# A change to a kernel

A Trainium2 kernel in raw Bass. Each change is traced through the code before it is run; then its result is given, and at the end why.

## The inputs

From the reference program:

~~~python
D_MODEL = 1024
BATCH = 1
SEQ = 512
DEPTH = 1
CTX_LEN = 256
GRID_W = 64
RET_HEADS = 8
RET_DK = 64
RET_DV = 64
QK_WIDTH = RET_HEADS * RET_DK
RET_WIDTH = RET_HEADS * RET_DV
RET_CHUNK = 128
ROPE_PAIRS_PER_AXIS = RET_DK // 4
ROPE_BASE = 10000.0
FNET_GROUPS = 4
FNET_GROUP_DIM = 128
FNET_WIDTH = FNET_GROUPS * FNET_GROUP_DIM
MIX_WIDTH = RET_WIDTH + FNET_WIDTH
Q_OFF = 0
K_OFF = Q_OFF + QK_WIDTH
V_OFF = K_OFF + QK_WIDTH
G_OFF = V_OFF + RET_WIDTH
F_OFF = G_OFF + RET_WIDTH
IN_WIDTH = F_OFF + FNET_WIDTH
PEER_HEADS = 8
PEER_D_KEY = 256
PEER_N_KEYS = 128
PEER_N_EXPERTS = PEER_N_KEYS * PEER_N_KEYS
PEER_TOPK = 16
PEER_BLOCK = 128
N_MOD = 6
EPS = 1e-6
kernel_name = 'hybrid_retention_fnet_peer_dit_layer'
_drawn_inputs = setup_inputs
def setup_inputs(seed: int = 0) -> dict:
    key = jax.random.key(seed)
    ks = jax.random.split(key, 24)
    f32 = jnp.float32
    def nrm(k, shape, scale):
        return jax.random.normal(k, shape, f32) * scale
    def gain(k, shape):
        return 1.0 + 0.05 * jax.random.normal(k, shape, f32)
    base_decay = -(5.0 + jnp.arange(RET_HEADS, dtype=f32)) * np.float32(np.log(2.0))
    return {
        'x': nrm(ks[0], (BATCH, SEQ, D_MODEL), 1.0),
        'c': nrm(ks[1], (BATCH, D_MODEL), 1.0),
        'ctx': nrm(ks[2], (BATCH, CTX_LEN, D_MODEL), 1.0),
        'c_ctx': nrm(ks[3], (D_MODEL,), 1.0),
        'w_ada': nrm(ks[4], (DEPTH, D_MODEL, N_MOD * D_MODEL), 0.5 * D_MODEL ** -0.5),
        'b_ada': nrm(ks[5], (DEPTH, N_MOD * D_MODEL), 0.01),
        'norm_pre_mix': gain(ks[6], (DEPTH, D_MODEL)),
        'norm_post_mix': gain(ks[7], (DEPTH, D_MODEL)),
        'w_in': nrm(ks[8], (DEPTH, D_MODEL, IN_WIDTH), D_MODEL ** -0.5),
        'ret_decay_fwd': base_decay[None, :] + nrm(ks[9], (DEPTH, RET_HEADS), 0.05),
        'ret_decay_bwd': base_decay[None, :] + nrm(ks[10], (DEPTH, RET_HEADS), 0.05),
        'ret_norm_gain': gain(ks[11], (DEPTH, RET_WIDTH)),
        'w_out': nrm(ks[12], (DEPTH, MIX_WIDTH, D_MODEL), MIX_WIDTH ** -0.5),
        'norm_pre_ffn': gain(ks[13], (DEPTH, D_MODEL)),
        'norm_post_ffn': gain(ks[14], (DEPTH, D_MODEL)),
        'peer_w_query': nrm(ks[15], (DEPTH, D_MODEL, PEER_HEADS * PEER_D_KEY), D_MODEL ** -0.5),
        'peer_sub_keys_1': nrm(ks[16], (DEPTH, PEER_N_KEYS, PEER_D_KEY // 2), (PEER_D_KEY // 2) ** -0.5),
        'peer_sub_keys_2': nrm(ks[17], (DEPTH, PEER_N_KEYS, PEER_D_KEY // 2), (PEER_D_KEY // 2) ** -0.5),
        'peer_u': nrm(ks[18], (DEPTH, PEER_N_EXPERTS, D_MODEL), D_MODEL ** -0.5),
        'peer_v': nrm(ks[19], (DEPTH, PEER_N_EXPERTS, D_MODEL), D_MODEL ** -0.5),
    }
def setup_inputs(seed=0):
    import zlib
    import numpy as np
    out = dict(_drawn_inputs(seed))
    spreads = {}
    factors = {'norm_post_ffn': 3.984}
    for name, (base, spread) in spreads.items():
        noise = np.random.default_rng([zlib.crc32(name.encode()), seed]).standard_normal(out[name].shape)
        drawn = base * np.exp(spread * noise) if base else spread * noise
        out[name] = jnp.asarray(drawn.astype(out[name].dtype))
    for name, factor in factors.items():
        out[name] = (out[name] * factor).astype(out[name].dtype)
    return out
~~~

## The kernel

This version passes the check below. Parts that the changes do not touch are left out, as marked.

~~~python
from contextlib import ExitStack
import numpy as np
import concourse.bass as bass
from concourse import mybir
F32 = mybir.dt.float32
F32R = mybir.dt.float32r
U32 = mybir.dt.uint32
F16 = mybir.dt.float16
ALU = mybir.AluOpType
ACT = mybir.ActivationFunctionType
AX = mybir.AxisListType.X
P = 128
D = 1024
KC = D // P
N = 512
TB = N // P
# ... lines 17 to 19 left out
HEADS = 8
DH = 64
PAIRS = HEADS // 2
W512 = 512
GROUPS = 4
EPS = 1e-6
# ... lines 26 to 29 left out
EB = 128
MASKW = N + N - P
NEG = -3.0e38
# ... lines 33 to 38 stand in the diff
CHUNK = 64
CHUNK_STEPS = CHUNK // TOK_STEP
GRP = 4
# ... lines 42 to 58 stand in the diff
    es = ExitStack()
    with es:
        def sem(name):
            return es.enter_context(nc.semaphore(name))
        base = 16896
        K = 1024
        rA = base
        rC = rA + 32 * K
# ... lines 67 to 70 left out
        rF = rJ + 16 * K
        rG = rF + 16 * K
        rB = rG + 16 * K
        rI = rB + 16 * K
        rS = rI + 16 * K
        small_at = [rS]
        def at(name, offset, shape, dt=F32):
            return nc.alloc_sbuf_tensor_at(name, [P] + shape, dt, offset=offset)
        def small(name, shape, dt=F32):
            size = 4 * int(np.prod(shape))
            t = at(name, small_at[0], shape, dt)
            small_at[0] += -(-size // 64) * 64
            assert small_at[0] <= 229344
            return t
# ... lines 85 to 88 left out
        mask = at("mask", rA, [2, MASKW])
        q_dec = at("q_dec", rA + 7 * K, [2, 2, N])
# ... lines 91 to 100 left out
        diag = at("diag", rG + 8 * K, [2, D])
        xT = at("xT", rA + 16 * K, [KC, N])
        cxT = at("cxT", rB + 8 * K, [KC, NCTX])
        gate = at("gate", rH, [TB, W512])
        gg = at("gg", rH, [2, D])
# ... lines 106 to 112 left out
        scores = at("scores", rE, [4, TB, N])
# ... lines 114 to 127 left out
        v_sb = at("v_sb", rG, [TB, W512])
# ... lines 129 to 132 left out
        qT = at("qT", rB, [PAIRS, N])
        kT = at("kT", rB + 8 * K, [PAIRS, N])
        f_hi = at("f_hi", rI, [TB, W512], F32R)
        f_lo = at("f_lo", rI + 8 * K, [TB, W512], F32R)
        ret_hi = at("ret_hi", rI, [PAIRS, N], F32R)
        ret_lo = at("ret_lo", rI + 8 * K, [PAIRS, N], F32R)
        delta = at("delta", rF, [MASKW])
# ... lines 140 to 147 stand in the diff
        s_work = at("s_work", rB, [2, PH, KEYS])
        cand = at("cand", rB + 8 * K, [PH, TOPK, TOPK])
        eq = at("eq", rI, [PH, TOPK, TOPK])
        w_stage = at("w_stage", rF, [2, EB, CHUNK])
        grp_g = at("grp_g", rF, [BUFS, GRP, N])
        grp_w = at("grp_w", rF + 32 * K, [BUFS, N // CHUNK, GRP, CHUNK])
        fin = at("fin", rF, [TB, D])
        colp = small("colp", [C_END])
        ident = small("ident", [P])
        rope_sb = small("rope_sb", [TB, ROPE_KINDS, 32])
        csil = small("csil", [KC, 2])
# ... lines 159 to 165 stand in the diff
        dfs_lo = small("dfs_lo", [2, P], F32R)
        mod_a = small("mod_a", [KC, 2])
        mod_b = small("mod_b", [KC, 2])
# ... lines 169 to 176 stand in the diff
        ck_dec = small("ck_dec", [2, CB, HEADS])
        s_diag = small("s_diag", [2, PAIRS, P])
        iota_b = small("iota_b", [P], F16)
        iota_k = small("iota_k", [TOPK])
# ... lines 181 to 187 left out
        cp = small("cp", [PICKS], U32)
        cpa = small("cpa", [2, PICKS], U32)
        sm = small("sm", [TB * PH])
        guard = small("guard", [1])
        junk = at("junk", rJ + 4 * K, [D])
        full2 = at("full2", rI, [2, N])
        junk2 = at("junk2", rF + 12 * K, [D])
        ps = es.enter_context(nc.psum_tensor("ps", [P, 8, 512], F32))
        cols_in, ident_ld, x_in, cx_in = sem("cols_in"), sem("ident_ld"), sem("x_in"), sem("cx_in")
# ... lines 197 to 203 stand in the diff
        iotas, silu_done, lg_step = sem("iotas"), sem("silu_done"), sem("lg_step")
        ada_done, rows_out, modc_done, part_done = sem("ada_done"), sem("rows_out"), sem("modc_done"), sem("part_done")
        mod2_sum, mod2_step, diag_done, gg_sum = sem("mod2_sum"), sem("mod2_step"), sem("diag_done"), sem("gg_sum")
        xt_taken, ct_taken = sem("xt_taken"), sem("ct_taken")
        lg_act = sem("lg_act")
        mod_step = sem("mod_step")
# ... lines 210 to 217 stand in the diff
            sem("dft1_done"), sem("y_r"), sem("y_l"), sem("dft2_done"), sem("four_r"), sem("four_l"))
        ret_step, ret_act, st_done, st_taken = sem("ret_step"), sem("ret_act"), sem("st_done"), sem("st_taken")
        ckd_done, ckw_done = sem("ckd_done"), sem("ckw_done")
# ... lines 221 to 229 stand in the diff
        top_step, exp_done, soft_step = (
            sem("top_step"), sem("exp_done"), sem("soft_step"))
        ptr_done, ptr_taken = sem("ptr_done"), sem("ptr_taken")
# ... lines 233 to 263 left out
        def _(sp):
            def load_unit(n):
                if n >= RAW:
                    sp.wait_ge(split_lo, n - RAW + 1)
                sp.dma_start(unit_dst(n), unit_src(n)).then_inc(raw_in[n % RAW], 16)
            def load_part(u):
                if u == 0:
                    sp.wait_ge(tr_done, 2 * KC)
                if u >= PART_RING:
                    sp.wait_ge(part_done, u - PART_RING + 1)
# ... lines 274 to 276 left out
            for kc in range(KC):
                sp.dma_start(ada_w[kc][:], w_ada[kc * P:(kc + 1) * P, 0:2 * D]).then_inc(ada_in[kc], 16)
            for n in range(n_units):
                if upto < 4 and n >= 20:
                    return
                if n == 8:
                    sp.dma_start(dft_raw[:], dft).then_inc(dft_in, 16)
# ... lines 284 to 324 left out
            def load_group(b, buf, k):
                g0 = b - k
                sp.dma_start(grp_g[:, buf, k, :], g_dram[:, bass.ds(b * N, N)]).then_inc(grp_in[buf], 16)
# ... lines 328 to 331 left out
            def load_v(b, p, free):
                if free is not None:
                    sp.wait_ge(v_lo, free)
                else:
                    sp.wait_ge(u_lo, EB - 2 + b + 1)
                sp.dma_start(blk_raw[:, p, :], v_nat[bass.ds(b * P, P), :]).then_inc(v_in[p], 16)
            for half in range(2):
                sp.wait_ge(w_stored[half], 16 * CHUNK_STEPS * (N // CHUNK // 2))
                sp.wait_ge(g_out[half], 8 * AHEAD)
# ... lines 341 to 348 left out
            for p in range(2):
                sp.wait_ge(g_out[p], 16 * (EB // 2))
# ... lines 351 to 361 left out
            for tb in range(TB):
                sp.wait_ge(fin_step, 2 * TB + 2 * (tb + 1))
                sp.dma_start(out.rearrange("(b p) d -> p b d", p=P)[:, tb, :], fin[:, tb, :]).then_inc(out_done, 16)
            sp.wait_ge(out_done, 16 * TB)
        @block.gpsimd
        def _(pool):
            pool.iota(iota_b[:], [[1, P]], base=0, channel_multiplier=0,
                      allow_small_or_imprecise_dtypes=True).then_inc(iotas, 1)
            pool.iota(iota_k[:], [[1, TOPK]], base=0, channel_multiplier=0,
                      allow_small_or_imprecise_dtypes=True).then_inc(iotas, 1)
            pool.iota(ck_pos[:, 0, :], [[-P, CB]], base=NCTX - 1, channel_multiplier=-1,
                      allow_small_or_imprecise_dtypes=True).then_inc(iotas, 1)
            pool.iota(ck_pos[:, 1, :], [[P, CB]], base=0, channel_multiplier=1,
# ... lines 375 to 382 stand in the diff
            pool.wait_ge(dft1_done, 8)
            pool.iota(pos_rows[:, 0, :], [[1, N]], base=1, channel_multiplier=0,
                      allow_small_or_imprecise_dtypes=True).then_inc(iotas, 1)
            pool.iota(pos_rows[:, 1, :], [[-1, N]], base=N, channel_multiplier=0,
                      allow_small_or_imprecise_dtypes=True).then_inc(iotas, 1)
            if upto < 5:
                return
            def rest(b, p):
                pool.wait_ge(u_hi, b + 1)
                pool.tensor_tensor(ws_lo[p][:], blk_raw[:, p, :], ws_hi[p][:].bitcast(F32), ALU.subtract).then_inc(u_lo, 1)
# ... lines 393 to 396 left out
        def _(act):
            act.dma_start(colp[:], cols).then_inc(cols_in, 16)
            act.dma_start(xs[:], x.rearrange("(b p) d -> p b d", p=P)).then_inc(x_in, 16)
# ... lines 400 to 406 stand in the diff
            act.activation(csil[:].rearrange("p c t -> p (c t)"), colp[:, C_C:C_BADA], ACT.Silu).then_inc(silu_done, 1)
            act.activation(lgt[:, 0, :], colp[:, C_DECP:C_END], ACT.Exp).then_inc(lg_act, 1)
            act.wait_ge(lg_step, 1)
            act.activation(lgt[:, 2, :], lgt[:, 1, :], ACT.Ln).then_inc(lg_act, 1)
            def squares(srcs, to, first):
                for m, (src, bank) in enumerate(srcs):
                    if first + m:
                        act.wait_ge(sq_done, first + m)
                    act.activation(junk[:] if to is None else to, src, ACT.Square,
                                   accum_out=ss[:, bank:bank + 1]).then_inc(sq_done, 1)
# ... lines 417 to 421 left out
            act.activation(rs[:, 0:6], ss[:, 0:6], ACT.Sqrt).then_inc(rt_done, 1)
            def round_full(src, dst, m):
                act.wait_ge(full_done, m + 1)
                act.activation(dst, src, ACT.Copy).then_inc(full_hi, 1)
            for kc in range(KC):
                act.wait_ge(tr_done, 2 * kc + 1)
                act.activation(xT[:, kc, :], ps[:, 4 + 2 * kc % 4, :], ACT.Copy).then_inc(xt_taken, 1)
            act.wait_ge(ada_done, 1)
            act.activation(mod_rows[0:2, 0:D], ps[0:2, 0:2, :].rearrange("p a n -> p (a n)"),
                           ACT.Copy).then_inc(rows_out, 1)
            def round_unit(n):
                s = n
# ... lines 434 to 439 stand in the diff
            def take_piece(p):
                act.wait_ge(split_used, 4 * p + 4)
                for tb in range(TB):
                    src = ps[:, x_banks[p][tb], :]
                    dst, f = [(k_sb[:, tb, :], ACT.Copy), (v_sb[:, tb, :], ACT.Copy), (f_hi[:, tb, :], ACT.Copy),
                              (q_sb[:, tb, :], ACT.Copy), (gate[:, tb, :], ACT.Silu)][p]
                    act.activation(dst, src, f).then_inc(proj_taken, 1)
                for cb in range(CB if p < 2 else 0):
                    src = ps[:, c_banks[p][cb], :]
                    act.activation([ck_sb, cv_sb][p][:, cb, :], src, ACT.Copy,
                                   scale=[DH ** -0.5, 1.0][p]).then_inc(proj_taken, 1)
# ... lines 451 to 465 left out
            for m in range(4):
                act.activation(dft_hi[:, 2 * m:2 * m + 2, :], dft_raw[:, 2 * m:2 * m + 2, :], ACT.Copy).then_inc(dft_r, 1)
            act.wait_ge(tail_in, 32)
            act.activation(dfs_hi[:], dfs_raw[:], ACT.Copy).then_inc(dft_r, 1)
            for m in range(8):
                act.wait_ge(qk_tr, m + 1)
                act.activation((kT if m < 4 else qT)[:, m % 4, :], ps[:, m % 4, :], ACT.Copy).then_inc(qk_taken, 1)
            def round_y(g):
                for t in range(2):
# ... lines 475 to 477 left out
                    act.activation(y_hi[:, g % 2, t, :], ps[:, 2 * g + t, :], ACT.Copy).then_inc(y_r, 1)
            def round_four(g):
                act.wait_ge(dft2_done, g + 1)
                act.activation(four_hi[:, g, :], ps[:, 2 * g, :], ACT.Copy).then_inc(four_r, 1)
# ... lines 482 to 489 left out
            if upto < 3:
                return
            act.wait_ge(ckd_done, 4)
# ... lines 493 to 503 stand in the diff
                    act.wait_ge(expo_done, h + 1)
# ... lines 505 to 529 stand in the diff
                    act.wait_ge(sq_done, 6 + m)
                    act.activation(junk2[:, 0:W512], ps[:, m, :], ACT.Square,
                                   accum_out=ss[:, m:m + 1]).then_inc(sq_done, 1)
            act.wait_ge(ms_done, 3)
            act.activation(rs[:, 0:4], ss[:, 0:4], ACT.Sqrt).then_inc(rt_done, 1)
            for tb in range(TB):
                act.wait_ge(x2_step, 2 * tb + 2)
                act.wait_ge(sq_done, 14 + tb)
                act.activation(junk2[:], x2[:, tb, :], ACT.Square, accum_out=ss[:, 4 + tb:5 + tb]).then_inc(sq_done, 1)
            act.wait_ge(ms_done, 4)
            act.activation(rs[:, 4:8], ss[:, 4:8], ACT.Sqrt).then_inc(rt_done, 1)
            for m in range(KC):
                round_full(full2[:, m % 2, :], hT_hi[:, m, :], 2 * KC + m)
            def take_q(m):
# ... lines 544 to 546 left out
                act.activation(q_t[:, m % 2, :], ps[:, 6 + m % 2, :], ACT.Copy).then_inc(q_taken, 1)
# ... lines 548 to 555 left out
            def round_u(b, p, used, used_value):
                act.wait_ge(blk_in[p], b * 8 + (16 - 8 * p))
                act.wait_ge(used, used_value)
                act.activation(ws_hi[p][:], blk_raw[:, p, :], ACT.Copy).then_inc(u_hi, 1)
# ... lines 560 to 564 left out
            def take_w(q, p, half, t0):
                for r in range(2):
# ... lines 567 to 569 left out
                    act.activation(dst, src, ACT.Copy, scale=1.0 / W_SCALE).then_inc(w_evac, 1)
# ... lines 571 to 624 left out
        def _(dve):
# ... lines 626 to 676 left out
            def rest_unit(n):
                dve.wait_ge(split_hi, n + 1)
                dve.tensor_tensor(ws_lo[n % SPLIT][:], raw[:, n % RAW, :], ws_hi[n % SPLIT][:].bitcast(F32),
                                  ALU.subtract).then_inc(split_lo, 1)
# ... lines 681 to 713 left out
            def rope_all(t, kind):
                for tb in range(TB):
# ... lines 716 to 721 left out
                    if rsteps[0] >= 10:
                        dve.wait_ge(rope_step, rsteps[0] - 5)
                    elif rsteps[0]:
                        dve.wait_ge(rope_step, rsteps[0])
                    for a in range(2):
                        dve.tensor_tensor(one[:, :, a, :], src[:, :, a, :], table(0), ALU.mult).then_inc(rope_step, 1)
                        dve.tensor_tensor(two[:, :, a, :], src[:, :, 1 - a, :], table(1 + a), ALU.mult).then_inc(rope_step, 1)
                    dve.wait_ge(rope_step, rsteps[0] + 4)
                    dve.tensor_tensor(t[:, tb, :], rope_tmp[:, s, 0, :], rope_tmp[:, s, 1, :], ALU.add).then_inc(rope_step, 1)
                    rsteps[0] += 5
            add_parts(0)
            for p in range(n_proj + 1):
                for j in range(4 if 0 < p < n_proj else 0):
                    rest_unit(4 * p + j)
                    add_parts(4 * p + j - 3)
                    if p == 4 and j == 0:
                        dve.wait_ge(mod2_sum, 1)
                        dve.tensor_tensor(mod2[:].rearrange("p g c -> p (g c)"), ps[:, 4, 0:4 * KC],
                                          colp[:, C_BADA + 2 * KC:C_BADA + 6 * KC], ALU.add).then_inc(mod2_step, 1)
# ... lines 741 to 747 left out
                if p == 1:
                    dve.wait_ge(proj_taken, 6)
                    dve.wait_ge(rope_in, 16)
                    rope_all(k_sb, 3)
                if p == 3:
                    dve.wait_ge(part_done, parts)
                    for tb in range(TB):
                        dve.wait_ge(proj_taken, 12 + tb + 1)
                        dve.tensor_tensor(f_lo[:, tb, :], ps[:, x_banks[2][tb], :], f_hi[:, tb, :].bitcast(F32),
                                          ALU.subtract).then_inc(f_rest, 1)
# ... lines 758 to 768 stand in the diff
                dve.wait_ge(dft_r, m + 1)
                dve.tensor_tensor(dft_lo[:, 2 * m:2 * m + 2, :], dft_raw[:, 2 * m:2 * m + 2, :],
                                  dft_hi[:, 2 * m:2 * m + 2, :].bitcast(F32), ALU.subtract).then_inc(dft_l, 1)
            dve.wait_ge(dft_r, 5)
            dve.tensor_tensor(dfs_lo[:], dfs_raw[:], dfs_hi[:].bitcast(F32), ALU.subtract).then_inc(dft_l, 1)
            def rest_y(g):
                for t in range(2):
                    dve.wait_ge(y_r, 2 * g + t + 1)
                    dve.tensor_tensor(y_lo[:, g % 2, t, :], ps[:, 2 * g + t, :], y_hi[:, g % 2, t, :].bitcast(F32),
                                      ALU.subtract).then_inc(y_l, 1)
            def rest_four(g):
                dve.wait_ge(four_r, g + 1)
                dve.tensor_tensor(four_lo[:, g, :], ps[:, 2 * g, :], four_hi[:, g, :].bitcast(F32),
                                  ALU.subtract).then_inc(four_l, 1)
            dve.wait_ge(iotas, 6)
# ... lines 784 to 792 left out
            rest_y(3)
            rest_four(2)
# ... lines 795 to 801 stand in the diff
            dve.wait_ge(ret_act, 1)
            for d in range(2):
                for jb in range(CB):
                    dve.tensor_tensor(ck_w[:, d, jb, :].rearrange("p (h e) -> p h e", h=HEADS),
                                      ck_sb[:, jb, :].rearrange("p (h e) -> p h e", h=HEADS),
                                      ck_dec[:, d, jb, :].unsqueeze(2).broadcast_to([P, HEADS, DH]),
                                      ALU.mult).then_inc(ckw_done, 1)
            def exponent(h):
# ... lines 810 to 815 left out
                dve.scalar_tensor_tensor(expo[:], r_fwd[:], lg[:, 8 + h:9 + h], expo[:], ALU.mult,
                                         ALU.add).then_inc(expo_done, 1)
            def masked(h):
                dve.wait_ge(mask_done, h + 1)
                if h >= 4:
# ... lines 821 to 829 stand in the diff
                    if c2 >= 2:
                        dve.wait_ge(ret_done, c2 - 1)
                    dve.tensor_tensor(q_dec[:, c2 % 2, d, :], qT[:, c2, :], dec_rows[:, d, :],
# ... lines 833 to 835 left out
            for d in range(2):
                for a in range(2):
                    src = ps[64 * a:64 * a + 64, 4 + d, :].rearrange("p (c m) -> p c m", c=PAIRS)
                    dve.tensor_copy(s_diag[64 * a:64 * a + 64, d, :, 64 * a:64 * a + 64],
                                    src[:, :, 64 * a:64 * a + 64]).then_inc(st_taken, 1)
            for h in range(HEADS):
                if h + 1 < HEADS:
                    exponent(h + 1)
# ... lines 844 to 878 stand in the diff
            dve.wait_ge(ms_done, 2)
            dve.tensor_scalar(ss[:, 0:4], ss[:, 0:4], 1.0 / D, EPS, ALU.mult, ALU.add).then_inc(ms_done, 1)
            dve.wait_ge(rt_done, 2)
            dve.reciprocal(rs[:, 0:4], rs[:, 0:4]).then_inc(rs_done, 1)
            dve.wait_ge(rs_done, 2)
            dve.wait_ge(x_again, 16)
            dve.wait_ge(gg_step, 2)
            for tb in range(TB):
                for half in range(2):
# ... lines 888 to 890 left out
                    dve.scalar_tensor_tensor(out_tmp[:, half, :], ps[:, 4 * half + tb, :], rs[:, tb:tb + 1],
                                             gg[:, 0, half * 512:half * 512 + 512], ALU.mult, ALU.mult).then_inc(y_scaled, 1)
                    dve.wait_ge(y_scaled, m + 1)
                    dve.tensor_tensor(x2[:, tb, half * 512:half * 512 + 512], x2[:, tb, half * 512:half * 512 + 512],
                                      out_tmp[:, half, :], ALU.add).then_inc(x2_step, 1)
            dve.wait_ge(sq_done, 18)
            dve.tensor_scalar(ss[:, 4:8], ss[:, 4:8], 1.0 / D, EPS, ALU.mult, ALU.add).then_inc(ms_done, 1)
            dve.wait_ge(rt_done, 3)
            dve.reciprocal(rs[:, 4:8], rs[:, 4:8]).then_inc(rs_done, 1)
# ... lines 900 to 902 left out
            for m in range(KC + 1):
                if m < KC:
# ... lines 905 to 907 left out
                    dve.tensor_scalar(full2[:, m % 2, :], ps[:, 1 + m % 6, :], mod2_a[:, m:m + 1], mod2[:, 1, m:m + 1],
                                      ALU.mult, ALU.add).then_inc(full_done, 1)
# ... lines 910 to 1051 left out
        def _(pe):
            def split_mm(o, lh, ll, rh, rl, start, stop):
                pe.matmul(o, lh, rh, start=start, stop=False, skip_group_check=True)
                pe.matmul(o, lh, rl, start=False, stop=False, skip_group_check=True)
                return pe.matmul(o, ll, rh, start=False, stop=stop, skip_group_check=True)
# ... lines 1057 to 1092 left out
            def unit_k(s):
                hi = ws_hi[s % SPLIT][:].rearrange("p (c n) -> p c n", c=2)
                lo = ws_lo[s % SPLIT][:].rearrange("p (c n) -> p c n", c=2)
# ... lines 1096 to 1098 left out
            def sum_parts():
                pe.wait_ge(part_done, parts)
                pe.wait_ge(iotas, 6)
                pe.wait_ge(proj_taken, 16)
                pe.wait_ge(f_rest, TB)
# ... lines 1104 to 1108 left out
            for p in range(n_proj):
                for j in range(4):
# ... lines 1111 to 1116 left out
                    hi, lo = unit_k(s)
                    rows_of = [(hT_hi, hT_lo, tb, x_banks[p][tb]) for tb in range(TB)]
                    rows_of += [(cT_hi, cT_lo, cb, c_banks[p][cb]) for cb in range(len(c_banks[p]))]
                    for r, (th, tl, tb, bank) in enumerate(rows_of):
                        if j == 0 and bank_free[p][r]:
                            pe.wait_ge(proj_taken, bank_free[p][r])
                        if p == 4 and j == 0 and r == 0:
# ... lines 1124 to 1129 stand in the diff
            if upto < 2:
                return
            for m in range(8):
                if m == 0:
                    pe.wait_ge(rope_step, 5 * TB)
                    pe.wait_ge(proj_taken, 20)
                if m == 4:
                    pe.wait_ge(rope_step, 10 * TB)
# ... lines 1138 to 1143 left out
            def dft1(g):
                for t in range(2):
                    bank = 2 * g + t
                    if bank < 4:
                        pe.wait_ge(qk_taken, 5 + bank)
                    else:
                        pe.wait_ge(proj_taken, 24)
# ... lines 1151 to 1173 left out
            for d in range(2):
                for c2 in range(PAIRS):
                    for jb in range(CB):
                        last = pe.matmul(ps[:, 4 + d, c2 * P:(c2 + 1) * P], ck_w[:, d, jb, c2 * P:(c2 + 1) * P],
                                         cv_sb[:, jb, c2 * P:(c2 + 1) * P], start=jb == 0, stop=jb == CB - 1)
            last.then_inc(st_done, 1)
# ... lines 1180 to 1241 stand in the diff
                if m >= 6:
                    pe.wait_ge(full_done, 2 * KC + m - 5)
                for tb in range(TB):
                    last = pe.transpose(ps[:, 1 + m % 6, tb * P:(tb + 1) * P], xn2[:, tb, m * P:(m + 1) * P], ident[:])
# ... lines 1246 to 1255 left out
            for m in range(2 * PH):
# ... lines 1257 to 1260 left out
                hi = ws_hi[s % SPLIT][:].rearrange("p (c n) -> p c n", c=KC)
                lo = ws_lo[s % SPLIT][:].rearrange("p (c n) -> p c n", c=KC)
# ... lines 1263 to 1271 left out
            def products(b, p, free):
# ... lines 1273 to 1275 left out
                hi = ws_hi[p][:].rearrange("p (c n) -> p c n", c=KC)
                lo = ws_lo[p][:].rearrange("p (c n) -> p c n", c=KC)
# ... lines 1278 to 1310 left out
            def mix_experts(b, p, first=False, final=False):
                pe.wait_ge(coef_l, b + 1)
                for tb in range(TB):
                    for half in range(2):
                        tok = slice(tb * P, (tb + 1) * P)
                        col = slice(half * 512, half * 512 + 512)
# ... lines 1317 to 1327 left out
        if dbg:
            es.close()
            here = locals()
            with nc.semaphore("dbg_sem") as ds, nc.Block() as blk2:
                @blk2.sync
# ... lines 1333 to 1339 stand in the diff
                        o = nc.dram_tensor("dbg_" + name, shp, F32, kind="ExternalOutput").ap()
                        src = t[:]
                        sp.dma_start(o, src.bitcast(F32)).then_inc(ds, 16)
                        sp.wait_ge(ds, 16 * (k + 1))
def tables():
    rows = N // GRID_W
    row_ids = np.repeat(np.arange(rows, dtype=np.float32), GRID_W)
    col_ids = np.tile(np.arange(GRID_W, dtype=np.float32), rows)
# ... lines 1348 to 1353 left out
    rope = np.ascontiguousarray(kinds.reshape(TB, P, ROPE_KINDS, 32).transpose(1, 0, 2, 3))
# ... lines 1355 to 1359 left out
    small = np.stack([np.cos(a), -np.sin(a)], axis=1) / 256.0
    f = np.float32
    return rope, np.ascontiguousarray(big.astype(f)), np.ascontiguousarray(small.astype(f)), np.eye(P, dtype=f)
def layout(x, c, ctx, c_ctx, w_ada, b_ada, norm_pre_mix, norm_post_mix, w_in, ret_decay_fwd, ret_decay_bwd,
           ret_norm_gain, w_out, norm_pre_ffn, norm_post_ffn, peer_w_query, peer_sub_keys_1, peer_sub_keys_2,
           peer_u, peer_v):
    def col(a, n):
        return np.asarray(a).reshape(n, P).T
    cc = np.stack([col(c[0], KC), col(c_ctx, KC)], axis=2).reshape(P, 2 * KC)
    dec = np.stack([np.asarray(ret_decay_fwd)[0], np.asarray(ret_decay_bwd)[0]])
# ... lines 1370 to 1382 stand in the diff
    import concourse.bacc as bacc
    nc = bacc.Bacc("TRN2", target_bir_lowering=False, num_devices=1)
    args = {n: nc.dram_tensor(n, list(s), F32, kind="ExternalInput").ap() for n, s in shapes.items()}
# ... lines 1386 to 1388 left out
    build(nc, **args, out=out, g_dram=g_dram, w_dram=w_dram, upto=upto, dbg=dbg)
# ... lines 1390 to 1396 left out
~~~

## The check

Each version is built for the chip and then run in the instruction-level simulator with its race detector on. The run must end, and the outputs must be finite and agree with the reference within bounds. A version can fail by a data race, a semaphore race, a deadlock, NaN or inf, wrong values, a read of memory that it has not written, or a refusal by the build. The simulator fills memory that was never written with NaN and refuses most reads of bytes that still belong to an earlier tile. The race detector takes semaphore waits and drains, with what follows from them, as order. Queue order serves between TensorE's matmuls and transposes, except in the row-tile case below; on another engine it does not order a compute instruction's write after an earlier compute instruction's read, whatever the distance. It also counts as data races, when nothing orders them, two engines on one PSUM bank and 32-partition quadrant, reads included; two matmuls from different row tiles of one tiling mode into one bank and quadrant; and two Pool instructions in which different Q7 cores both read or both write the same 16 partitions, the cores being counted from each operand's start partition. A wait on an engine's compute instruction covers its earlier compute instructions. Most reads of SBUF or PSUM bytes last written under another tensor's name are refused, padding included.

## Change 1, to the kernel above

~~~diff
--- before.py
+++ after.py
@@ -33,6 +33,7 @@
 RAW = 4
 SPLIT = 4
 PART_RING = 4
+OUT_ORDER = (2, 3, 0, 1)
 PART_A = 48
 TOK_STEP = 8
 PART_B = N // TOK_STEP
@@ -42,17 +43,17 @@
 BUFS = 4
 AHEAD = 8
 W_SCALE = 2.0 ** 14
-C_C, C_BADA, C_NPM, C_NPF, C_POST, C_DECP, C_DECH, C_END = 0, 16, 64, 72, 80, 96, 104, 120
+C_C, C_BADA, C_NPM, C_NPF, C_POST, C_RET, C_DECP, C_DECH, C_END = 0, 16, 64, 72, 80, 96, 100, 108, 124
 ROPE_KINDS = 6
 def plan_units():
     units = []
     for piece in (1, 2, 4, 0, 3):
         units += [("in", piece * W512, j) for j in range(4)]
     for half in range(2):
-        units += [("out", half * W512, j) for j in range(4)]
+        units += [("out", half * W512, j) for j in OUT_ORDER]
     units += [("q", c * P, 0) for c in range(2 * PH)]
     return units
-def build(nc, x, ctxt, cols, w_ada, ret_g, w_in, w_out, w_q, keys, u_t, v_nat, rope, dft, dft_small, ident_in,
+def build(nc, x, ctxt, cols, w_ada, w_in, w_out, w_q, keys, u_t, v_nat, rope, dft, dft_small, ident_in,
           out, g_dram, w_dram, upto=99, dbg=None):
     units = plan_units()
     n_units = len(units)
@@ -140,8 +141,9 @@
         r_fwd = at("r_fwd", rF + 3584, [MASKW])
         r_bwd = at("r_bwd", rF + 7168, [MASKW])
         expo = at("expo", rF + 10752, [MASKW])
-        ret_tmp = at("ret_tmp", rF, [2, W512])
-        mix_r = at("mix_r", rF + 4 * K, [TB, W512])
+        ret_sq = at("ret_sq", rI + 12 * K, [2, N])
+        ret_rs = at("ret_rs", rA + 15 * K, [PAIRS, N])
+        mix_r = at("mix_r", rF, [PAIRS, N])
         xn2 = at("xn2", rG, [TB, D])
         out_tmp = at("out_tmp", rF, [2, 512])
         s_all = at("s_all", rF, [TB, 2 * PH * KEYS])
@@ -159,7 +161,6 @@
         ones = small("ones", [P])
         mod2 = small("mod2", [4, KC])
         mod2_a = small("mod2_a", [KC])
-        ret_gain = small("ret_gain", [W512])
         keys_sb = small("keys_sb", [2, KEYS])
         dfs_raw = small("dfs_raw", [2, P])
         dfs_hi = small("dfs_hi", [2, P], F32R)
@@ -169,8 +170,7 @@
         mod_t = small("mod_t", [KC, 2])
         ss = small("ss", [8])
         rs = small("rs", [8])
-        ss_ret = small("ss_ret", [TB, HEADS])
-        rs_ret = small("rs_ret", [TB, HEADS])
+        blocks = small("blocks", [P])
         lg = small("lg", [24])
         lgt = small("lgt", [6, 24])
         ck_pos = small("ck_pos", [2, CB])
@@ -197,7 +197,6 @@
         rope_in, tail_in, dft_in, x_again = sem("rope_in"), sem("tail_in"), sem("dft_in"), sem("x_again")
         ada_in = [sem(f"ada_in{k}") for k in range(KC)]
         part_in = [sem(f"part_in{i}") for i in range(PART_RING)]
-        gain_in = sem("gain_in")
         raw_in = [sem(f"raw_in{i}") for i in range(RAW)]
         ada_used, split_hi, split_lo, split_used = (
             sem("ada_used"), sem("split_hi"), sem("split_lo"), sem("split_used"))
@@ -210,8 +209,7 @@
         sq_done, ms_done, rt_done, rs_done = sem("sq_done"), sem("ms_done"), sem("rt_done"), sem("rs_done")
         xn_done = sem("xn_done")
         tr_done, full_done, full_hi, full_lo = sem("tr_done"), sem("full_done"), sem("full_hi"), sem("full_lo")
-        proj_taken, f_rest, rope_step, gate_done = (
-            sem("proj_taken"), sem("f_rest"), sem("rope_step"), sem("gate_done"))
+        proj_taken, f_rest, rope_step = sem("proj_taken"), sem("f_rest"), sem("rope_step")
         dft_r, dft_l = sem("dft_r"), sem("dft_l")
         qk_tr, qk_taken = sem("qk_tr"), sem("qk_taken")
         dft1_done, y_r, y_l, dft2_done, four_r, four_l = (
@@ -221,9 +219,9 @@
         expo_done, mask_done, sc_done, msc_done, ret_done = (
             sem("expo_done"), sem("mask_done"), sem("sc_done"), sem("msc_done"), sem("ret_done"))
         dec_done, qd_done = sem("dec_done"), sem("qd_done")
-        rsq_done, rss_done, rrt_done, nrm_step, mixr_done = (
-            sem("rsq_done"), sem("rss_done"), sem("rrt_done"), sem("nrm_step"), sem("mixr_done"))
-        mtr_done, ret_r, ret_l = sem("mtr_done"), sem("ret_r"), sem("ret_l")
+        rsq_done, rsum_done, rms_done, rrt_done, rinv_done, normed, mixr_done, ret_r, ret_l = (
+            sem("rsq_done"), sem("rsum_done"), sem("rms_done"), sem("rrt_done"), sem("rinv_done"), sem("normed"),
+            sem("mixr_done"), sem("ret_r"), sem("ret_l"))
         gg_step, x2_step = sem("gg_step"), sem("x2_step")
         y_scaled = sem("y_scaled")
         q_taken, s_done, s_taken = sem("q_taken"), sem("s_done"), sem("s_taken")
@@ -375,8 +373,13 @@
                       allow_small_or_imprecise_dtypes=True).then_inc(iotas, 1)
             pool.memset(s_diag[:], 0.0).then_inc(iotas, 1)
             pool.memset(ones[:], 1.0).then_inc(iotas, 1)
+            pool.memset(blocks[:], 0.0).then_inc(iotas, 1)
+            pool.wait_ge(iotas, 7)
+            for a in range(2):
+                pool.memset(blocks[64 * a:64 * a + 64, 64 * a:64 * a + 64], 1.0).then_inc(iotas, 1)
             if upto < 3:
                 return
+            pool.wait_ge(iotas, 9)
             pool.wait_ge(qk_tr, 8)
             pool.iota(delta[:], [[1, MASKW]], base=-(N - P), channel_multiplier=-1,
                       allow_small_or_imprecise_dtypes=True).then_inc(iotas, 1)
@@ -400,7 +403,6 @@
             act.dma_start(cx[:], ctxt.rearrange("(b p) d -> p b d", p=P)).then_inc(cx_in, 16)
             act.dma_start(ident[:], ident_in).then_inc(ident_ld, 16)
             act.dma_start(rope_sb[:], rope).then_inc(rope_in, 16)
-            act.dma_start(ret_gain[:], ret_g.broadcast_to([P, W512])).then_inc(gain_in, 16)
             act.dma_start(dfs_raw[:], dft_small).then_inc(tail_in, 16)
             act.dma_start(keys_sb[:], keys).then_inc(tail_in, 16)
             act.wait_ge(cols_in, 16)
@@ -434,6 +436,8 @@
                 raw_ready(act, n)
                 if s < SPLIT:
                     act.wait_ge(ada_used, s + 1)
+                if 20 <= s < 20 + SPLIT:
+                    act.wait_ge(ret_done, 3 if s < 22 else 4)
                 if s >= SPLIT:
                     act.wait_ge(split_used, s - SPLIT + 1)
                 act.activation(ws_hi[s % SPLIT][:], raw[:, n % RAW, :], ACT.Copy).then_inc(split_hi, 1)
@@ -493,11 +497,16 @@
             act.activation(ck_dec[:], ck_dec[:], ACT.Exp).then_inc(ret_act, 1)
             def decays(c2):
                 for d in range(2):
-                    act.wait_ge(iotas, 9)
+                    act.wait_ge(iotas, 12)
                     if 2 * c2 + d >= 2:
                         act.wait_ge(qd_done, 2 * c2 + d - 1)
                     act.activation(dec_rows[:, d, :], pos_rows[:, d, :], ACT.Exp,
                                    scale=lg[:, d * PAIRS + c2:d * PAIRS + c2 + 1]).then_inc(dec_done, 1)
+            def square(c2):
+                act.wait_ge(ret_done, c2 + 1)
+                if c2 >= 2:
+                    act.wait_ge(rsum_done, c2 - 1)
+                act.activation(ret_sq[:, c2 % 2, :], ps[:, 4 + c2, :], ACT.Square).then_inc(rsq_done, 1)
             for c2 in range(PAIRS):
                 decays(c2)
                 for h in (2 * c2, 2 * c2 + 1):
@@ -505,25 +514,32 @@
                     if h >= 2:
                         act.wait_ge(msc_done, 4 * (h - 1))
                     act.activation(mask[:, h % 2, :], expo[:], ACT.Exp).then_inc(mask_done, 1)
-            for ib in range(TB):
-                act.wait_ge(ret_done, PAIRS)
-                if ib >= 2:
-                    act.wait_ge(rss_done, ib - 1)
-                act.activation(ret_tmp[:, ib % 2, :], ps[:, 4 + ib, :], ACT.Square).then_inc(rsq_done, 1)
-            act.wait_ge(rss_done, TB + 1)
-            act.activation(rs_ret[:], ss_ret[:], ACT.Sqrt).then_inc(rrt_done, 1)
+                if c2 >= 2:
+                    square(c2 - 2)
+            square(2)
+            round_unit(20)
+            square(3)
+            round_unit(21)
             for c2 in range(PAIRS):
-                act.wait_ge(mtr_done, c2 + 1)
-                act.activation(ret_hi[:, c2, :], ps[:, c2, :], ACT.Copy).then_inc(ret_r, 1)
-            for r in range(2):
-                act.wait_ge(gg_sum, r + 1)
-                act.activation(gg[:, r, :], ps[:, 4 + 2 * r:6 + 2 * r, :].rearrange("p a n -> p (a n)"),
-                               ACT.Copy).then_inc(gg_step, 1)
+                act.wait_ge(rms_done, c2 + 1)
+                act.activation(ret_rs[:, c2, :], ret_rs[:, c2, :], ACT.Sqrt).then_inc(rrt_done, 1)
+            for c2 in range(PAIRS):
+                act.wait_ge(mixr_done, c2 + 1)
+                act.activation(ret_hi[:, c2, :], mix_r[:, c2, :], ACT.Copy).then_inc(ret_r, 1)
+                if c2 == 1:
+                    round_unit(22)
+            round_unit(23)
             if upto < 4:
                 return
-            for m in range(8):
-                round_unit(20 + m)
             for half in range(2):
+                if half == 0:
+                    for m in range(4):
+                        round_unit(24 + m)
+                    act.wait_ge(mixr_done, PAIRS)
+                    for r in range(2):
+                        act.wait_ge(gg_sum, r + 1)
+                        act.activation(gg[:, r, :], ps[:, 4 + 2 * r:6 + 2 * r, :].rearrange("p a n -> p (a n)"),
+                                       ACT.Copy).then_inc(gg_step, 1)
                 act.wait_ge(split_used, 24 + 4 * half)
                 for tb in range(TB):
                     m = 4 * half + tb
@@ -758,11 +774,6 @@
                 if p == 4:
                     dve.wait_ge(proj_taken, 20)
                     rope_all(q_sb, 0)
-                if p == 5:
-                    dve.wait_ge(proj_taken, 24)
-                    dve.wait_ge(gain_in, 16)
-                    dve.tensor_tensor(gate[:], gate[:], ret_gain[:].unsqueeze(1).broadcast_to([P, TB, W512]),
-                                      ALU.mult).then_inc(gate_done, 1)
             if upto < 2:
                 return
             for m in range(4):
@@ -795,7 +806,7 @@
             rest_four(3)
             if upto < 3:
                 return
-            dve.wait_ge(iotas, 7)
+            dve.wait_ge(iotas, 10)
             dve.tensor_scalar(r_fwd[:], delta[:], 0.0, None, ALU.max).then_inc(ret_step, 1)
             dve.tensor_scalar(r_bwd[:], delta[:], -1.0, 0.0, ALU.mult, ALU.max).then_inc(ret_step, 1)
             dve.wait_ge(dft1_done, 8)
@@ -821,9 +832,13 @@
                     dve.wait_ge(ret_done, (h - 4) // 2 + 1)
                 for jb in range(TB):
                     dve.wait_ge(sc_done, 4 * h + jb + 1)
+                    bank = (4 * h + jb) % 3
                     lo = N - P - P * jb
-                    dve.tensor_tensor(scores[:, h % 4, jb, :], ps[:, jb, :], mask[:, h % 2, lo:lo + N],
+                    dve.tensor_tensor(scores[:, h % 4, jb, :], ps[:, bank, :], mask[:, h % 2, lo:lo + N],
                                       ALU.mult).then_inc(msc_done, 1)
+            def mean_square(c2):
+                dve.wait_ge(rsum_done, c2 + 1)
+                dve.tensor_scalar(ret_rs[:, c2, :], ps[:, 3, :], 1.0 / DH, EPS, ALU.mult, ALU.add).then_inc(rms_done, 1)
             def decayed(c2):
                 for d in range(2):
                     dve.wait_ge(dec_done, 2 * c2 + d + 1)
@@ -844,35 +859,37 @@
                 if h % 2 == 0:
                     decayed(h // 2)
                 masked(h)
+                if h in (5, 7):
+                    mean_square((h - 5) // 2)
+            mean_square(2)
+            rest_unit(20)
+            mean_square(3)
+            rest_unit(21)
+            for m in range(PAIRS + 2):
+                if m < PAIRS:
+                    dve.wait_ge(rrt_done, m + 1)
+                    dve.reciprocal(ret_rs[:, m, :], ret_rs[:, m, :]).then_inc(rinv_done, 1)
+                if 1 <= m <= PAIRS:
+                    c2 = m - 1
+                    dve.wait_ge(rinv_done, c2 + 1)
+                    dve.tensor_tensor(mix_r[:, c2, :], ps[:, 4 + c2, :], ret_rs[:, c2, :], ALU.mult).then_inc(normed, 1)
+                if m >= 2:
+                    c2 = m - 2
+                    dve.wait_ge(normed, c2 + 1)
+                    dve.scalar_tensor_tensor(mix_r[:, c2, :], mix_r[:, c2, :], colp[:, C_RET + c2:C_RET + c2 + 1],
+                                             gate[:, c2, :], ALU.mult, ALU.mult).then_inc(mixr_done, 1)
+            for c2 in range(PAIRS):
+                dve.wait_ge(ret_r, c2 + 1)
+                dve.tensor_tensor(ret_lo[:, c2, :], mix_r[:, c2, :], ret_hi[:, c2, :].bitcast(F32),
+                                  ALU.subtract).then_inc(ret_l, 1)
             dve.wait_ge(mod2_step, 4)
             for r, g in enumerate((0, 3)):
                 dve.tensor_tensor(diag[:, r, :].rearrange("p (c n) -> p c n", c=KC),
                                   ident[:].unsqueeze(1).broadcast_to([P, KC, P]),
                                   mod2[:, g, :].unsqueeze(2).broadcast_to([P, KC, P]), ALU.mult).then_inc(diag_done, 1)
-            for ib in range(TB):
-                dve.wait_ge(rsq_done, ib + 1)
-                dve.tensor_reduce(ss_ret[:, ib, :], ret_tmp[:, ib % 2, :].rearrange("p (h e) -> p h e", h=HEADS), AX,
-                                  ALU.add).then_inc(rss_done, 1)
-            dve.wait_ge(rss_done, TB)
-            dve.tensor_scalar(ss_ret[:], ss_ret[:], 1.0 / DH, EPS, ALU.mult, ALU.add).then_inc(rss_done, 1)
-            dve.wait_ge(rrt_done, 1)
-            dve.reciprocal(rs_ret[:], rs_ret[:]).then_inc(nrm_step, 1)
-            dve.wait_ge(nrm_step, 1)
-            dve.wait_ge(gate_done, 1)
-            for ib in range(TB):
-                m3 = mix_r[:, ib, :].rearrange("p (h e) -> p h e", h=HEADS)
-                dve.tensor_tensor(m3, ps[:, 4 + ib, :].rearrange("p (h e) -> p h e", h=HEADS),
-                                  rs_ret[:, ib, :].unsqueeze(2).broadcast_to([P, HEADS, DH]), ALU.mult).then_inc(nrm_step, 1)
-            for ib in range(TB):
-                dve.wait_ge(nrm_step, 2 + ib)
-                dve.tensor_tensor(mix_r[:, ib, :], mix_r[:, ib, :], gate[:, ib, :], ALU.mult).then_inc(mixr_done, 1)
-            for c2 in range(PAIRS):
-                dve.wait_ge(ret_r, c2 + 1)
-                dve.tensor_tensor(ret_lo[:, c2, :], ps[:, c2, :], ret_hi[:, c2, :].bitcast(F32),
-                                  ALU.subtract).then_inc(ret_l, 1)
             if upto < 4:
                 return
-            for m in range(8):
+            for m in range(2, 8):
                 rest_unit(20 + m)
             dve.wait_ge(sq_done, 14)
             dve.tensor_tensor(ss[:, 0:4], ss[:, 0:4], ss[:, 4:8], ALU.add).then_inc(ms_done, 1)
@@ -1124,6 +1141,11 @@
                             pe.wait_ge(mod2_step, 1)
                         for kk in range(2):
                             kc = 2 * j + kk
+                            if p == 4:
+                                col = slice(tb * P, (tb + 1) * P)
+                                last = split_mm(ps[:, bank, :], hi[:, kk, col], lo[:, kk, col], th[:, kc, :],
+                                                tl[:, kc, :], kc == 0, kc == KC - 1)
+                                continue
                             last = split_mm(ps[:, bank, :], th[:, kc, tb * P:(tb + 1) * P], tl[:, kc, tb * P:(tb + 1) * P],
                                             hi[:, kk, :], lo[:, kk, :], kc == 0, kc == KC - 1)
                     last.then_inc(split_used, 1)
@@ -1180,62 +1202,68 @@
             def score(h):
                 r = slice(64 * (h % 2), 64 * (h % 2) + 64)
                 for jb in range(TB):
-                    if h:
-                        pe.wait_ge(msc_done, 4 * (h - 1) + jb + 1)
-                    pe.matmul(ps[:, jb, :], kT[r, h // 2, jb * P:(jb + 1) * P], qT[r, h // 2, :], start=True,
+                    n = 4 * h + jb
+                    if n >= 3:
+                        pe.wait_ge(msc_done, n - 2)
+                    pe.matmul(ps[:, n % 3, :], kT[r, h // 2, jb * P:(jb + 1) * P], qT[r, h // 2, :], start=True,
                               stop=True).then_inc(sc_done, 1)
             def outputs(c2):
                 pe.wait_ge(qd_done, 2 * c2 + 2)
-                pe.wait_ge(msc_done, 8 * c2 + 8)
                 if c2 == 0:
                     pe.wait_ge(st_taken, 4)
-                for ib in range(TB):
-                    bank = ps[:, 4 + ib, :]
-                    for d in range(2):
-                        pe.matmul(bank[:, c2 * P:(c2 + 1) * P], q_dec[:, c2 % 2, d, ib * P:(ib + 1) * P],
-                                  s_diag[:, d, c2, :], start=d == 0, stop=False, skip_group_check=True)
-                    for h in (2 * c2, 2 * c2 + 1):
-                        for jb in range(TB):
-                            last = pe.matmul(bank[:, h * DH:(h + 1) * DH], scores[:, h % 4, jb, ib * P:(ib + 1) * P],
-                                             v_sb[:, jb, h * DH:(h + 1) * DH], start=False, stop=jb == TB - 1,
-                                             skip_group_check=True)
+                for d in range(2):
+                    pe.matmul(ps[:, 4 + c2, :], s_diag[:, d, c2, :], q_dec[:, c2 % 2, d, :], start=d == 0, stop=False,
+                              skip_group_check=True)
+                pe.wait_ge(msc_done, 8 * c2 + 8)
+                for h in (2 * c2, 2 * c2 + 1):
+                    a = h % 2
+                    for jb in range(TB):
+                        last = pe.matmul(ps[64 * a:64 * a + 64, 4 + c2, :], v_sb[:, jb, h * DH:(h + 1) * DH],
+                                         scores[:, h % 4, jb, :], start=False, stop=jb == TB - 1,
+                                         skip_group_check=True)
                 last.then_inc(ret_done, 1)
+            def sum_squares(c2):
+                pe.wait_ge(rsq_done, c2 + 1)
+                if c2:
+                    pe.wait_ge(rms_done, c2)
+                pe.matmul(ps[:, 3, :], blocks[:], ret_sq[:, c2 % 2, :], start=True, stop=True).then_inc(rsum_done, 1)
+            pe.wait_ge(iotas, 9)
             for c2 in range(PAIRS + 1):
                 if c2 < PAIRS:
                     score(2 * c2)
                     score(2 * c2 + 1)
+                if c2 >= 2:
+                    sum_squares(c2 - 2)
                 if c2:
                     outputs(c2 - 1)
-            pe.wait_ge(msc_done, 4 * HEADS)
-            pe.wait_ge(mixr_done, TB)
-            for c2 in range(PAIRS):
-                for ib in range(TB):
-                    last = pe.transpose(ps[:, c2, ib * P:(ib + 1) * P], mix_r[:, ib, c2 * P:(c2 + 1) * P], ident[:])
-                last.then_inc(mtr_done, 1)
-            pe.wait_ge(diag_done, 2)
-            for r in range(2):
-                for half in range(2):
-                    last = pe.matmul(ps[:, 4 + 2 * r + half, :], ones[:], diag[:, r, half * 512:half * 512 + 512],
-                                     start=True, stop=True)
-                last.then_inc(gg_sum, 1)
+            sum_squares(PAIRS - 1)
             if upto < 4:
                 return
             for half in range(2):
-                for j in range(4):
-                    s = 20 + 4 * half + j
+                if half == 1:
+                    pe.wait_ge(diag_done, 2)
+                    for r in range(2):
+                        for half in range(2):
+                            last = pe.matmul(ps[:, 4 + 2 * r + half, :], ones[:], diag[:, r, half * 512:half * 512 + 512],
+                                             start=True, stop=True)
+                        last.then_inc(gg_sum, 1)
+                for n, j in enumerate(OUT_ORDER):
+                    s = 20 + 4 * half + n
                     pe.wait_ge(split_lo, s + 1)
+                    if half == 0 and n == 0:
+                        pe.wait_ge(rms_done, PAIRS)
+                    if half == 0 and j < 2:
+                        pe.wait_ge(ret_l, 2 * j + 2)
+                    if half == 1 and n == 0:
+                        pe.wait_ge(gg_step, 2)
                     hi, lo = unit_k(s)
                     for tb in range(TB):
-                        if j == 0 and half == 0:
-                            pe.wait_ge(ret_l, PAIRS)
-                        if j == 0 and half == 1:
-                            pe.wait_ge(gg_step, 2)
                         for kk in range(2):
                             kc = 2 * j + kk
                             mh, ml = (ret_hi, ret_lo) if kc < 4 else (four_hi, four_lo)
                             last = split_mm(ps[:, 4 * half + tb, :], mh[:, kc % 4, tb * P:(tb + 1) * P],
                                             ml[:, kc % 4, tb * P:(tb + 1) * P], hi[:, kk, :], lo[:, kk, :],
-                                            kc == 0, kc == KC - 1)
+                                            n == 0 and kk == 0, n == 3 and kk == 1)
                     last.then_inc(split_used, 1)
             pe.wait_ge(xn_done, 10)
             for m in range(KC):
@@ -1333,7 +1361,6 @@
                 def _(sp):
                     sp.wait_ge(rope_in, 16)
                     sp.wait_ge(tail_in, 32)
-                    sp.wait_ge(gain_in, 16)
                     for k, name in enumerate(dbg):
                         t = here[name]
                         shp = list(t.shape)
@@ -1370,13 +1397,13 @@
     dec_pairs = np.repeat(dec.reshape(2, PAIRS, 2).transpose(2, 0, 1).reshape(2, 2 * PAIRS), DH, axis=0)
     dec_heads = np.broadcast_to(dec.reshape(1, 2 * HEADS), (P, 2 * HEADS))
     cols = np.concatenate([cc, col(b_ada[0], 6 * KC), col(norm_pre_mix[0], KC), col(norm_pre_ffn[0], KC),
-                           col(norm_post_mix[0], KC), col(norm_post_ffn[0], KC), dec_pairs,
+                           col(norm_post_mix[0], KC), col(norm_post_ffn[0], KC), col(ret_norm_gain[0], PAIRS), dec_pairs,
                            dec_heads], axis=1)
     keys = np.stack([np.asarray(peer_sub_keys_1)[0].T, np.asarray(peer_sub_keys_2)[0].T], axis=1)
     u_t = np.asarray(peer_u)[0].reshape(EB, P, KC, P).transpose(0, 3, 2, 1).reshape(EB, P, D)
     rope, dft, dft_small, ident = tables()
     return {"x": np.asarray(x)[0], "ctxt": np.asarray(ctx)[0], "cols": cols, "w_ada": np.asarray(w_ada)[0],
-            "ret_g": np.asarray(ret_norm_gain), "w_in": np.asarray(w_in)[0], "w_out": np.asarray(w_out)[0],
+            "w_in": np.asarray(w_in)[0], "w_out": np.asarray(w_out)[0],
             "w_q": np.asarray(peer_w_query)[0], "keys": keys, "u_t": u_t, "v_nat": np.asarray(peer_v)[0],
             "rope": rope, "dft": dft, "dft_small": dft_small, "ident_in": ident}
 def program(shapes, upto=99, dbg=()):
~~~

### Trace

1. Hunks in order.
 - `OUT_ORDER=(2,3,0,1)` reorders w_out units 20..27.
 - Column offsets gain `C_RET`; `ret_g` leaves `build` and `layout`.
 - New tensors: `ret_sq` (rI+12K, 4K), `ret_rs` (rA+15K, 8K), `mix_r` (rF, 8K), `blocks` (512 B). Gone: `ret_tmp`, `ret_gain`, `ss_ret`, `rs_ret`.
 - Semaphores `gain_in`, `gate_done`, `rss_done`, `nrm_step`, `mtr_done` go; `rsum_done`, `rms_done`, `rinv_done`, `normed` come.
 - Pool builds `blocks`, raising the `iotas` counts.
 - ACT: `ret_done` wait in `round_unit`, `square`, Sqrt on `ret_rs`, `ret_hi` from `mix_r`, `gg` moved.
 - DVE: gate-gain product gone; score bank (4h+jb)%3; `mean_square` on bank 3; normalisation; diag later; rest units 20, 21 early.
 - PE: transposed gate projection, three-bank scores, transposed outputs in banks 4..7, `sum_squares`, gg sums in half 1, reordered out projection.
 - Debug wait dropped; host columns extended.

2. Columns. 16+48+8+8+8+8=96, then 4, 8, 16 give 124 = `C_END`. `C_DECP:C_END` is still 24 wide, as `lgt` needs. `col(ret_norm_gain[0], PAIRS)` puts feature c2*128+p at partition p, column c2. Small space: colp rounds to 512 bytes in both versions, and the total shrinks.

3. `iotas` counts: iota_b 1, iota_k 2, ck_pos 3 and 4, s_diag 5, ones 6, blocks 7, its two ones-blocks 8 and 9, delta 10, pos_rows 11 and 12. DVE waits 10 for delta, ACT waits 12 for pos_rows, PE waits 9 for blocks. The waits for 6 still cover ones. Can Q7 cores clash? The memset starting at partition 64 has cores 0..3 on 64..127. `wait_ge(iotas, 7)` stands before it and `wait_ge(iotas, 9)` before delta; the two block memsets touch disjoint partitions.

4. Gate. For p==4, `lhsT` is `hi[:, kk, col]` (128 features) and the moving operand is `th[:, kc, :]`, 512 tokens. Bank `x_banks[p][tb]` then holds features tb*128.. by tokens, one bank wide, accumulated kc 0..7. `take_piece` stores Silu in `gate[:, tb, :]`, so `gate[:, c2, :]` is pair c2 transposed. Does DVE's gate read lack a wait, with the p==5 wait removed? ACT's later `mask_done` instructions are waited for, and a wait covers ACT's earlier ones.

5. Scores. n=4h+jb, bank n%3; for n>=3 the wait is msc_done>=n-2, i.e. item n-3 has been read. n=3 waits 1, n=16 waits 14, n=31 waits 29. Odd and even heads use row tiles 64 and 0; that wait also puts the earlier matmul of the bank behind its reader. DVE reads `(4*h+jb)%3`, the same bank.

6. Outputs. `s_diag` stationary with `q_dec` moving gives value features by tokens. The d=0 matmul starts over the whole bank and sets all its bits, d=1 adds, then `v_sb` (K=128, M=64) adds into partitions 64a..64a+63. The Trainium skill's PSUM page makes the missing first flag an add where bits are set, and they are set on all four quadrants. Row tile is 0 for all. Banks 4 and 5 held the states, and `st_taken` 4 guards them.

7. Order through the pair loop: is there a cycle?
 - ACT c2=2: decays(2), masks 4 and 5, square(0), which needs ret_done 1.
 - PE gives that at c2=1. PE c2=2: scores 4, 5, sum_squares(0), outputs(1).
 - DVE h=5: masked(5), then mean_square(0), needing rsum_done 1. It does not block anything sum_squares(0) needs, as score(5)'s last wait is msc 21.
 - h=6: exponent(7) needs mask 6; ACT's decays(3) waits qd_done 5 and 6, given at h=4. h=7: masked(7), mean_square(1); PE sum_squares(1) needs rsq_done 2 and rms_done 1.
 - End: sum_squares(2) (rsq 3, rms 2), outputs(3), sum_squares(3) (rsq 4, rms 3). ACT: square(2), round 20, square(3), round 21. DVE: mean_square(2), rest 20, mean_square(3), rest 21. Each need is produced earlier in its partner's stream.

8. `ret_sq` slots: square(2) waits rsum_done 1, square(3) waits 2. It overlays f_lo and later ret_lo[2..3]; ret_lo follows ret_r, mixr_done and rms_done 4, hence rsum_done 4. Bank 3: `rms_done` c2 precedes each rewrite.

9. Normalisation. `blocks` sums 64 squares per head over partitions and broadcasts them; 1/DH, EPS, Sqrt, reciprocal follow, each with rms, rrt, rinv waits. `normed` takes one PSUM operand. The scalar_tensor_tensor multiplies by the gain column and gate after `normed`. `mix_r` (rF..rF+8K) lies over delta, r_fwd and part of r_bwd, whose DVE readers precede the waited `rinv_done`; expo starts at rF+10752, past it. Squares by ACT and `normed` by DVE share banks 4..7, but Sqrt comes after all squares, so `rrt_done` orders them.

10. Out projection. Units 20..23 carry j=2,3,0,1. Unit 20 reads four_hi/lo; four_l precedes rms_done on DVE. Banks 0..2 are free by the same wait (masked(7) precedes), bank 3 by rms_done 4. j=0 waits ret_l 2, j=1 waits 4. Start is at n==0, kk==0 and stop at n==3, kk==1, per bank.
 The inner `for half in range(2)` shadows the outer name. It ends with half=1, and the outer value there is 1, so s=24+n and the banks 4..7 stay right.

11. Tail cycle. ACT round 27 needs split_used 24; PE unit 23 needs split_lo 24 from DVE, which comes after ret_lo and diag. ret_lo needs ret_r 4; ACT's round 22 between needs its `raw_ready`, split_used 19 and ret_done 4. PE then waits diag_done 2, sums into banks 4..7 (DVE's reads precede diag), ACT copies, PE waits gg_step 2. `gg` overlays gate; `mixr_done, PAIRS` closes that.

12. out_tmp and junk2 over rF: DVE waits sq_done 14, behind split_used 28, behind all ret_l. ACT waits split_used 24 before junk2, and the expo readers are earlier still.

13. What cannot be read: the offsets of pos_rows, dec_rows, ck_w and ws_hi/ws_lo, and SP's x_again wait. If pos_rows or dec_rows sat at rA+15K, mean_square(0) would collide with decays(3), since it writes `ret_rs[:, 0, :]`. ck_w is exactly 8K and dead by then, and 15K+8K plus two 4K tensors gives 31K, inside rA's 32K, so a fitting layout exists. The waits ret_done 3 and 4 for units 20/21 and 22/23 match ws slots paired over scores[0..1] and scores[2..3], heads 4,5 and 6,7. Those lines are left out; nothing printed contradicts them.

14. Weighing. No printed line yields a fault. The riskiest new access is `ret_rs` at rA+15K during the loop, left to unseen offsets; after it, early `ws_hi` writes over scores, closed by `act.wait_ge(ret_done, 3 if s < 22 else 4)` if slots pair as assumed. The forecast is a pass, with a data race as the alternative.

Verdict before the run: it passes the check (chance of passing: 72 in 100).

### Result

The version passed the check.

## Why change 1 passed

A near version failed with a data race:

~~~text
RaceCondition: Serialization hazard (Pool instruction with Q7 core 0 writing SBUF partitions 64-79 then Pool instruction with Q7 core 4 writing SBUF partitions 64-79): the earlier instruction is Pool instruction #14 and engine Pool is only synchronized with Pool instructions through #12 when the current instruction issues; two Q7 cores both reading, or both writing, the same 16 SBUF partitions at the same time can corrupt data and hang the Pool engine (seen on trn2 hardware). Make the Pool engine wait for the earlier instruction's completion before it issues the current one.
Earlier instruction:
[cut]
~~~

From that version to this one:

~~~diff
--- before.py
+++ after.py
@@ -380,4 +380,5 @@
             if upto < 3:
                 return
+            pool.wait_ge(iotas, 9)
             pool.wait_ge(qk_tr, 8)
             pool.iota(delta[:], [[1, MASKW]], base=-(N - P), channel_multiplier=-1,
@@ -890,8 +891,4 @@
                 return
             for m in range(2, 8):
-                rest_unit(20 + m)
-            if upto < 4:
-                return
-            for m in range(8):
                 rest_unit(20 + m)
             dve.wait_ge(sq_done, 14)
~~~

The place most easily broken is the Pool stream. The change adds two memsets of 1.0 into `blocks`, the second with its operand starting at partition 64. By the rule of the check, Q7 cores are counted from the operand's start partition, so that memset has core 0 on partitions 64-79. The next full-height Pool instruction, `pool.iota(delta[:], ...)`, has core 4 writing 64-79. The two write different tensors, but the hazard concerns partitions, not bytes.

`pool.wait_ge(iotas, 9)` keeps it right: two iotas into `iota_b` and `iota_k`, two into `ck_pos`, the memsets of `s_diag`, `ones` and `blocks`, and the two block memsets make 9. Before them, `pool.wait_ge(iotas, 7)` protects against the full-height instructions.

The near version lacks the wait for 9. It also repeats a loop of `rest_unit` calls on DVE, which issues no Pool instruction and so is not what the message reports. The message names exactly core 0 then core 4 writing 64-79; in the printed Pool stream that pair is the second block memset and the `delta` iota. `pool.wait_ge(qk_tr, 8)` did not cover it there: PE's printed wait for `iotas` 9 stands later, before the score loop. The rule comes from the message and the text of the check; the message says that the hazard has been seen on trn2 hardware.

The trace in hindsight. Step 3 decided it: it counted `iotas` to 9 and placed `wait_ge(iotas, 9)` before `delta`, though it did not say that without it core 0 and core 4 would meet on partitions 64-79. Step 14 ranked `ret_rs` and `ws_hi` as riskier and did not name the Pool line.

On DVE, `mean_square(0)` runs at h=5, before `decayed(3)` at h=6.

Steps 13 and 14 rested on left-out offsets and assumed slot pairing; for the simulator the result settles both.

To carry over. When Pool instructions are added whose operands start at a partition other than 0, check for a wait on their completion before the next Pool instruction that writes the same partitions from another core, even into another tensor.
